# A change to a kernel

A Trainium2 kernel in raw Bass for eight cores. Each change is traced through the code before it is run; then its result is given, and at the end why.

## The inputs

From the reference program:

~~~python
D_MODEL = 1024
BATCH = 8
SEQ = 4096
DEPTH = 1
DEC_BATCH = 8
DEC_SEQ = 64
CHUNK = 64
HEAD_DIM = 64
SSM_WIDTH = D_MODEL // 2
SSM_HEADS = SSM_WIDTH // HEAD_DIM
SSM_GROUPS = 2
D_STATE = 128
CONV_W = 4
CONV_DIM = SSM_WIDTH + 2 * SSM_GROUPS * D_STATE
ATTN_WIDTH = D_MODEL - SSM_WIDTH
ATTN_HEADS = ATTN_WIDTH // HEAD_DIM
KV_HEADS = 2
Q_PER_KV = ATTN_HEADS // KV_HEADS
WINDOW = 128
WIN_CHUNKS = WINDOW // CHUNK
D_FF = 256 * math.ceil(8 * D_MODEL / (3 * 256))
IN_COLS = SSM_WIDTH + CONV_DIM + SSM_HEADS + ATTN_WIDTH + 2 * KV_HEADS * HEAD_DIM
V_COL_START = IN_COLS - KV_HEADS * HEAD_DIM
LN_EPS = 1e-5
RMS_EPS = 1e-5
DEEPNORM_ALPHA = (2.0 * DEPTH) ** 0.25
DEEPNORM_BETA = (8.0 * DEPTH) ** -0.25
def setup_inputs(seed: int = 0) -> dict:
    key = jax.random.key(seed)
    ks = jax.random.split(key, 24)
    f32 = jnp.float32
    def nrm(k, shape, scale):
        return scale * jax.random.normal(k, shape, f32)
    x_prompt = nrm(ks[0], (BATCH, SEQ, D_MODEL), 1.0)
    x_sample = nrm(ks[1], (DEC_BATCH, DEC_SEQ, D_MODEL), 1.0)
    state_conv = nrm(ks[2], (DEPTH, DEC_BATCH, CONV_W - 1, CONV_DIM), 1.0)
    state_ssm = nrm(ks[3], (DEPTH, DEC_BATCH, SSM_HEADS, HEAD_DIM, D_STATE), 0.1)
    cache_k = nrm(ks[4], (DEPTH, DEC_BATCH, WINDOW, KV_HEADS, HEAD_DIM), 1.0)
    cache_v = nrm(ks[5], (DEPTH, DEC_BATCH, WINDOW, KV_HEADS, HEAD_DIM), 1.0)
    w_in = nrm(ks[6], (DEPTH, D_MODEL, IN_COLS), D_MODEL ** -0.5)
    w_in = w_in * jnp.where(jnp.arange(IN_COLS) >= V_COL_START, DEEPNORM_BETA, 1.0).astype(f32)
    conv_w = nrm(ks[7], (DEPTH, CONV_W, CONV_DIM), CONV_W ** -0.5)
    conv_b = nrm(ks[8], (DEPTH, CONV_DIM), 0.01)
    dt0 = jnp.exp(jax.random.uniform(ks[9], (DEPTH, SSM_HEADS), f32, math.log(1e-3), math.log(1e-1)))
    dt_bias = dt0 + jnp.log(-jnp.expm1(-dt0))
    a_log = jnp.log(jax.random.uniform(ks[10], (DEPTH, SSM_HEADS), f32, 1.0, 16.0))
    d_skip = 1.0 + nrm(ks[11], (DEPTH, SSM_HEADS), 0.1)
    ssm_norm_w = 1.0 + nrm(ks[12], (DEPTH, SSM_WIDTH), 0.02)
    attn_sinks = nrm(ks[13], (DEPTH, ATTN_HEADS), 0.5)
    w_out = nrm(ks[14], (DEPTH, D_MODEL, D_MODEL), DEEPNORM_BETA * D_MODEL ** -0.5)
    ln1_g = 1.0 + nrm(ks[15], (DEPTH, D_MODEL), 0.02)
    ln1_b = nrm(ks[16], (DEPTH, D_MODEL), 0.02)
    w_gate = nrm(ks[17], (DEPTH, D_MODEL, D_FF), D_MODEL ** -0.5)
    w_up = nrm(ks[18], (DEPTH, D_MODEL, D_FF), D_MODEL ** -0.5)
    w_down = nrm(ks[19], (DEPTH, D_FF, D_MODEL), DEEPNORM_BETA * D_FF ** -0.5)
    ln2_g = 1.0 + nrm(ks[20], (DEPTH, D_MODEL), 0.02)
    ln2_b = nrm(ks[21], (DEPTH, D_MODEL), 0.02)
    return {'x_prompt': x_prompt, 'x_sample': x_sample, 'state_conv': state_conv, 'state_ssm': state_ssm,
            'cache_k': cache_k, 'cache_v': cache_v, 'w_in': w_in, 'conv_w': conv_w, 'conv_b': conv_b,
            'dt_bias': dt_bias, 'a_log': a_log, 'd_skip': d_skip, 'ssm_norm_w': ssm_norm_w,
            'attn_sinks': attn_sinks, 'w_out': w_out, 'ln1_g': ln1_g, 'ln1_b': ln1_b, 'w_gate': w_gate,
            'w_up': w_up, 'w_down': w_down, 'ln2_g': ln2_g, 'ln2_b': ln2_b}
~~~

## The kernel

This version passes the check below. Parts that the changes do not touch are left out, as marked.

~~~python
import numpy as np
import ml_dtypes
from contextlib import ExitStack
import concourse.bass as bass
import concourse.mybir as mybir
from concourse.bass_utils import run_bass_kernel_spmd
F32 = mybir.dt.float32
BF16 = mybir.dt.bfloat16
F32R = mybir.dt.float32r
AF = mybir.ActivationFunctionType
ALU = mybir.AluOpType
ALPHA = 2.0 ** 0.25
LN_EPS = 1e-5
RMS_EPS = 1e-5
IDF, TRI, MST, ONE, CW, CBI, DTB, ALOG, SNK, TOKM, MHALF = 0, 128, 256, 384, 512, 544, 552, 560, 568, 576, 577
G1C, B1C, DSK, WN, L1G, L1B, L2G, L2B, NCF = 584, 592, 600, 608, 1120, 2144, 3168, 4192, 5216
IDB, BIAS, NCB = 0, 128, 2176
NPC, RING = 43, 6
P_Z, P_Q, P_KV, P_X, P_G, P_D = 0, 2, 4, 5, 9, 31
FIRST = (5, 6, 7, 8, 4, 2, 3, 0, 1)
def interleave(main, side, first=0):
    out, n, done = [], len(main) - first, 0
    for k, item in enumerate(main):
        out.append(item)
        if k >= first:
            due = len(side) * (k - first + 1) // n
            out += side[done:due]
            done = due
    return out + side[done:]
def build(NP=32):
    nc = bass.Bass("TRN2", target_bir_lowering=False)
    TALL = NP * 128
    NT = NP // 4 + 1
    LAST = NT - 1
    NB = [1] + [4] * (NP // 4)
    def g0(t):
        return 4 * t - 3 if t else 0
    def row0(t, b):
        return (4 * (t - 1) + b) * 128
    def din(name, shape, dt=F32):
        return nc.dram_tensor(name, shape, dt, kind="ExternalInput").ap()
    def dout(name, shape, dt=F32):
        return nc.dram_tensor(name, shape, dt, kind="ExternalOutput").ap()
# ... lines 44 to 64 left out
    wscr = nc.dram_tensor("wscr", [NPC, 128, 2048], BF16, kind="Internal").ap()
    wscr_v = [wscr[i].rearrange("p (k c) -> p k c", c=256) for i in range(NPC)]
    es = ExitStack()
    with es:
        def sb(name, shape, dt=F32):
            return es.enter_context(nc.sbuf_tensor("sb_" + name, shape, dt))
        def sem(name):
            return es.enter_context(nc.semaphore(name))
# ... lines 73 to 77 left out
        slots = [sb(f"slot{i}", [128, 8, 256], BF16) for i in range(RING)]
# ... lines 79 to 82 left out
        act_b = sb("act", [128, 22, 512], BF16)
        act_s = sb("act_s", [128, 22, 64], BF16)
# ... lines 85 to 89 left out
        def sample(*dims):
            n, o = int(np.prod(dims)), taken[0]
            taken[0] += n
            ap = free_b[:, o:o + n]
            return ap if len(dims) == 1 else ap.rearrange("p (a b) -> p a b", b=dims[1])
# ... lines 95 to 100 left out
        UPP = sb("up", [128, 8, 512], BF16)
        UQ = sb("uq", [128, 4, 512], BF16)
        UZ = sb("uz", [128, 4, 512], BF16)
# ... lines 104 to 106 left out
        MT = [pre_ld[:, 1024 + 512 * i:1536 + 512 * i].bitcast(BF16).rearrange("p (h l) -> p h l", h=8)
              for i in range(2)]
        L_t = sb("L", [128, 8, 128])
        L = L_t[:]
# ... lines 111 to 120 left out
        S = sb("S", [128, 512])
# ... lines 122 to 129 left out
        PT = [xT[:, 2 * i:2 * i + 2, :] for i in range(2)]
# ... lines 131 to 143 left out
        def ln_small(k):
            return {n_: sb(f"{k}_{n_}", [128, w]) for n_, w in (("st", 12), ("mv", 2), ("ve", 1), ("rstd", 1), ("nmr", 1))}
        ln1 = [ln_small(f"l1{i}") for i in range(5)]
        ln2 = [ln_small(f"l2{i}") for i in range(5)]
        def ix(t, b):
            return b if t else 4
        def nd(t):
            return 5 if t == 1 else 4
        def rows(t, b):
            return hb[t % 2][b] if t else hbS
        def cols(b):
            return slice(b * 128, (b + 1) * 128)
        def x_of(t, kc, b):
            return xT[:, kc, cols(b)] if t else xT_s[:, kc, :]
        def up_of(t, c, b):
            return UPP[:, c, cols(b)] if t else UPP_s[:, c, :]
        def pre_of(t):
            return Upre if t else Upre_s
        def decay_of(t):
            return decay if t else decay_s
        def MT_of(t, par):
            return MT[par] if t else MT_s
        def e_of(t, k, b):
            n8 = nd(t if t else 1) * 8
            o = k * n8 + 8 * ix(t, b)
            return edt[:, o:o + 8]
        banks = [es.enter_context(nc.psum_tensor(f"bank{2 * i}", [128, 1024], F32)) for i in range(4)]
        def bank(k):
            return banks[k // 2][:, k % 2 * 512:(k % 2 + 1) * 512]
        def pair(k):
            return banks[k // 2][:]
        def cfc(off, n):
            return cf[:, off:off + n]
# ... lines 177 to 180 left out
        evac = [sem(f"bank{i}_emptied") for i in range(8)]
        pe_xt, pe_z, pe_zh, pe_q, pe_k, pe_v, pe_kvo, pe_dt, pe_x, pe_tail, pe_ht = map(sem, (
            "pe_xt", "pe_z", "pe_zh", "pe_q", "pe_k", "pe_v", "pe_kvo", "pe_dt", "pe_x", "pe_tail", "pe_ht"))
        pe_cum, pe_sc, pe_pv, pe_fa, pe_seg, pe_ya, pe_st, pe_so, pe_mt, pe_oa, pe_gu, pe_dn, pe_ini, pe_gus, pe_hts = map(sem, (
            "pe_cum", "pe_sc", "pe_pv", "pe_fa", "pe_seg", "pe_ya", "pe_st", "pe_so", "pe_mt", "pe_oa", "pe_gu",
            "pe_dn", "pe_ini", "pe_gus", "pe_hts"))
        act_ab, act_tap, act_silu, act_dt, act_edt, act_sb, act_sq, act_n1, act_n2, act_kvo = map(sem, (
            "act_ab", "act_tap", "act_silu", "act_dt", "act_edt", "act_sb", "act_sq", "act_n1", "act_n2", "act_kvo"))
        dve_init, dve_kvh, dve_hal, dve_halo, dve_cv, dve_dt, dve_dtA, dve_cum, dve_L, dve_xdt, dve_xdte, dve_MT = map(
# ... lines 190 to 201 left out
        d_slot = [sem(f"d_slot{i}") for i in range(RING)]
        d_xb = [sem(f"d_xb{i}") for i in range(4)]
        d_x = [sem(f"d_x{i}") for i in range(4)]
        d_y = [[sem(f"d_y{j}{i}") for i in range(4)] for j in range(2)]
        def chunks(w):
            return 8 if w < P_D or (w - P_D) % 3 < 2 else 6
        def mixer_slots(t):
            blocks = ([(0, 0)] if t == 1 else []) + [(t, b) for b in range(4)]
            slots_ = []
            steps = [("L", 0, None), ("sc", 0, 0), ("ya", 1, None), ("fa", 0, None), ("sc", 0, 1), ("bb", 1, None),
                     ("oa", 2, None), ("seg", 0, None), ("st", 1, None), ("pv", 0, None), ("gn", 1, None),
                     ("MT", 0, None), ("ob", 2, None), ("mt", 1, None)]
            if t == 1:
                steps.insert(2, ("mt", 2, None))
                steps.pop()
            for k in range(len(blocks) + 2):
                s_ = []
                for st, lag, half in steps:
                    if 0 <= k - lag < len(blocks):
                        tt, b = blocks[k - lag]
                        s_.append((st, tt, b if half is None else 2 * b + half))
                        if st == "st" and (tt, b) in ((0, 0), (LAST, 3)):
                            s_.append(("so", tt, 0))
                slots_.append(s_)
            return slots_
        def projections(t):
            out = [("kvh", t, 0)]
            for st, n in (("z", 2), ("q", 2), ("k", 1), ("v", 1), ("dt", 1), ("kvo", 1), ("hal", 1), ("x", 4)):
                if st != "kvo" or t == LAST:
                    out += [(st, t, i) for i in range(n)]
            return out
        def first_projections():
# ... lines 234 to 247 left out
            return out
        def norm2(t):
            return [(t, b) for b in range(4)] + ([(0, 0)] if t == 1 else [])
        ORDER = [("xb", 0, 0), ("xb", 1, 0), ("xt", 0, 0)] + [("xt", 1, c) for c in range(4)]
        left = []
        for t in range(1, NT + 1):
# ... lines 254 to 275 left out
            ORDER += interleave(gu, conv) if gu else conv
            if t + 1 < NT:
                ORDER.append(("xb", t + 1, 0))
            dn = [("dn", t - 1, u) for u in range(8 * nd(t - 1))] if t > 1 else []
            before_stage = {"dtb": 2, "ya": 1, "oa": 1, "pv": 1, "mt": 3}
            xts = [("xt", t + 1, c) for c in range(4)] if t + 1 < NT else []
            if t < NT:
                ms = mixer_slots(t)
# ... lines 284 to 295 left out
                ORDER += interleave(queue[:-2], xts) + queue[-2:] if len(queue) > 2 else xts + queue
                ORDER += last
            else:
                ORDER += dn
        for st in ("la", "lb"):
            ORDER += [(st,) + p for p in norm2(LAST)]
        seq, stage_count = {}, {}
        for item in ORDER:
            stage_count[item[0]] = stage_count.get(item[0], 0) + 1
            seq[item] = stage_count[item[0]]
        def no(st, t, i=0):
            return seq[(st, t, i)]
        LOADS, load_no, slot_sum = [], {}, []
        for it in range(1, NT + 1):
            for t, ws in ((it, range(P_G) if it > 1 else FIRST), (it - 1, range(P_G, NPC))):
                if 1 <= t < NT:
                    for w in ws:
                        n = load_no[(t, w)] = len(LOADS)
                        LOADS.append((t, w))
                        slot_sum.append((slot_sum[n - RING] if n >= RING else 0) + 16 * (n >= P_G + RING))
        def group(w):
            return ((w - P_G) // 2, 2) if w < P_D else (11 + (w - P_D) // 3, 3)
        def slot_of(t, w):
            return load_no[(max(t, 1), w)] % RING
        def piece_here(e, t, w):
            n = load_no[(max(t, 1), w)]
            if n < P_G + RING:
                e.wait_ge(d_first[w], 16 if n < P_G else 32)
            else:
                e.wait_ge(d_slot[n % RING], slot_sum[n])
        def used(t, w):
            if w < 2:
                return pe_z, no("z", t, w)
            if w < 4:
                return pe_q, 2 * no("q", t, w - 2)
            if w == P_KV:
                if t in (1, LAST):
                    return pe_kvo, 1 if t == 1 else 2
                return pe_v, no("v", t)
            if w < P_G:
                return (pe_tail, 4 + w - P_X + 1) if t == LAST else (pe_x, 2 * no("x", t, w - P_X))
            if w < P_D:
                i, up = (w - P_G) // 2, (w - P_G) % 2
                return (pe_gus, 2 * i + 1 + up) if t == 1 else (pe_gu, 4 * no("gu", t, i) - 1 + up)
            return pe_dn, no("dn", t, 2 * ((w - P_D) // 3 * nd(t) + nd(t)) - 1) // 2
        def kbs(gb):
            return [1] if gb == 1 else [0, 1]
        HN, n = {}, 0
        for st, t, i in ORDER:
# ... lines 345 to 349 left out
        EV, BK = {}, {}
        def ev_part(key, less):
            return EV[key][0], EV[key][1] - less
        def sp_program():
# ... lines 354 to 358 left out
            e.dma_start(out=kvtok[:, 128:256], in_=cv_d[:, :]).then_inc(d_ini, 16)
            e.dma_start(out=sbuf_s[:], in_=sinit_d[:, :]).then_inc(d_ini, 16)
            def load(n):
                t, w = LOADS[n]
                e.wait_ge(*used(*LOADS[n - RING]))
                if w < P_G:
                    e.wait_ge(d_store[w], 16)
                elif t == 1:
                    e.wait_ge(d_conv[group(w)[0]], 16 * group(w)[1])
                nk = chunks(w)
                e.dma_start(out=slots[n % RING][:, 0:nk, :], in_=wscr_v[w][:, 0:nk, :]).then_inc(d_slot[n % RING], 16)
            def store(w):
                piece_here(e, 1, w)
                e.dma_start(out=wscr_v[w], in_=slots[slot_of(1, w)][:]).then_inc(d_store[w], 16)
            def load_x(t):
                for b in range(4):
                    if t >= 3:
                        e.wait_ge(d_y[t % 2][b], 16 * ((t - 1) // 2))
                    r0 = row0(t, b)
                    e.dma_start(out=hb[t % 2][b][:], in_=x_d[r0:r0 + 128, :]).then_inc(d_x[b], 16)
# ... lines 379 to 381 left out
            load_x(1)
            e.dma_start(out=cf[:, L1G:], in_=cf_d[:, L1G:]).then_inc(d_rows, 16)
            for n in range(P_G + RING, len(LOADS)):
                t, w = LOADS[n]
                if w == P_D and t + 1 < NT:
                    load_x(t + 1)
                load(n)
            e.wait_ge(d_out, 16 * 2)
# ... lines 390 to 393 left out
            for j in range(2):
                for b in range(4):
                    e.wait_ge(d_y[j][b], 16 * len(range(2 - j, NT, 2)))
        def pool_program():
            e = nc.gpsimd
            def convert(w):
                n = chunks(w) * 256
                e.dma_start(out=wscr[w][:, 0:n], in_=wp_d[w][:, 0:n]).then_inc(d_conv[group(w)[0]], 16)
            def rsqrt(var, s, mine, n):
                e.tensor_scalar(out=s["ve"][:], in0=var, scalar1=LN_EPS, scalar2=None, op0=ALU.add).then_inc(mine, 1)
                e.wait_ge(mine, n + 1)
                e.tensor_tensor(out=s["rstd"][:], in0=s["ve"][:], in1=mhalf, op=ALU.pow).then_inc(mine, 1)
                e.wait_ge(mine, n + 2)
                e.tensor_scalar(out=s["nmr"][:], in0=s["mv"][:, 0:1], scalar1=s["rstd"][:], scalar2=-1.0, op0=ALU.mult,
                                op1=ALU.mult).then_inc(mine, 1)
            def affine(dst, gcol, bcol, mine, n):
                e.tensor_tensor(out=dst[:], in0=dst[:], in1=cfc(gcol, 1024), op=ALU.mult).then_inc(mine, 1)
                e.wait_ge(mine, n + 1)
                e.tensor_tensor(out=dst[:], in0=dst[:], in1=cfc(bcol, 1024), op=ALU.add).then_inc(mine, 1)
            def load_cast(w):
                n = load_no[(1, w)]
                if n >= RING:
                    e.wait_ge(*used(1, LOADS[n - RING][1]))
                    e.wait_ge(d_store[LOADS[n - RING][1]], 16)
                e.dma_start(out=slots[n % RING][:].rearrange("p k c -> p (k c)"), in_=wp_d[w]).then_inc(d_first[w], 16)
            def load_again(n):
                w, old = LOADS[n][1], LOADS[n - RING][1]
                e.wait_ge(*used(1, old))
                e.wait_ge(d_store[old], 16)
                e.wait_ge(d_store[w], 16)
                e.dma_start(out=slots[n % RING][:], in_=wscr_v[w]).then_inc(d_first[w], 16)
            def load_rows(t):
                for b in range(4):
                    r0 = row0(t, b)
                    e.dma_start(out=xb[:, b, :], in_=x_d[r0:r0 + 128, :]).then_inc(d_xb[b], 16)
            l1n, l2n, hn, yn = [0], [0], [0], [0]
            for st, t, i in ORDER:
                gb = g0(t) + i
                if st == "xb":
# ... lines 433 to 435 left out
                    else:
                        if t > 2:
                            e.wait_ge(pe_gu, 4 * no("gu", t - 2, 10))
                        if t != 2:
                            load_rows(t)
# ... lines 441 to 455 left out
                elif st == "gu" and t == 1:
                    if i > 1:
                        e.wait_ge(pe_gu, 4 * no("gu", 1, i - 2))
                    for w in range(P_D + i, P_D + i + 1) if i else range(P_D, P_D + 2):
                        convert(w + (i > 0))
# ... lines 461 to 470 left out
                elif st == "bb":
                    par = gb % 2
                    e.wait_ge(act_sq, 2 * (gb + 1))
                    e.tensor_scalar(out=rms[par][:], in0=rss[par][:], scalar1=1.0 / 256, scalar2=RMS_EPS, op0=ALU.mult,
                                    op1=ALU.add).then_inc(pool_rms, 1)
                    e.wait_ge(pool_rms, 2 * gb + 1)
                    e.tensor_tensor(out=rrs[par][:], in0=rms[par][:], in1=cf[:, MHALF:MHALF + 2],
# ... lines 478 to 505 left out
        def pe_program():
            e = nc.tensor
            def claim(ks, key, n=1):
                for k in ks:
                    if released[k]:
                        e.wait_ge(*released[k])
                emptied[ks[0]] += n
                for k in ks:
                    released[k] = (evac[ks[0]], emptied[ks[0]])
                EV[key], BK[key] = released[ks[0]], ks[0]
                return ks[0]
            rot = {"dense": 0, "pair": 0, "ht": 0, "dn": 0, "gu": 0}
            def dense(key, n=1):
                rot["dense"] += 1
                return bank(claim([rot["dense"] % 4], key, n))
            def two(key, n=1, tail_=False):
                rot["pair"] += 1
                k = 2 + 2 * (rot["pair"] % 3) if not tail_ else 4 + 2 * (rot["pair"] % 2)
                return claim([k, k + 1], key, n)
            e.wait_ge(d_cb, 16)
            for st, t, i in ORDER:
# ... lines 527 to 693 left out
                elif st == "so":
                    e.wait_ge(*EV[("st", t, nb - 1)])
                    k = two(("so", t))
                    for c in range(4):
                        m = e.transpose(bank(k)[:, cols(c)], S[:, cols(c)], ident_f)
                    m.then_inc(pe_so, 1)
                elif st == "mt":
                    e.wait_ge(dve_gn, 2 * no("gn", t, i))
                    e.wait_ge(*EV[("pv", t, i)])
                    k = two(("mt", t, i))
                    pt = bank(k).bitcast(BF16)
                    for c in range(4):
                        e.transpose(pt[:, cols(c)], gn[par][:, cols(c)], ident_b)
                    for c in range(4):
                        m = e.transpose(pt[:, cols(4 + c)], att[par][:, cols(c)], ident_b)
                    m.then_inc(pe_mt, 1)
                elif st == "oa":
                    e.wait_ge(*EV[("mt", t, i)])
                    if gb == 0:
                        e.wait_ge(d_wout, 16)
                    k = two(("oa", t, i), 1, i == 3)
                    for dh in range(2):
                        for kc in range(8):
                            m = e.matmul(bank(k + dh), mix[par][:, kc, :], wout[:, kc, dh * 512:(dh + 1) * 512],
                                         start=kc == 0, stop=kc == 7)
                    m.then_inc(pe_oa, 1)
                elif st == "ht":
                    if i == 0:
# ... lines 722 to 727 left out
                elif st == "hts":
                    rot["ht"] += 1
                    pt = bank(claim([4 + rot["ht"] % 4], ("hts", 0)))
                    for c in range(8):
                        m = e.transpose(pt[:, c * 64:(c + 1) * 64], hbS[0:64, cols(c)], ident_f[0:64, 0:64])
                    m.then_inc(pe_hts, 1)
                elif st == "gu":
                    if i == 0:
# ... lines 736 to 739 left out
                    for jj in range(2):
                        for up in range(2):
# ... lines 742 to 745 left out
                            for kc in range(8):
                                m = e.matmul(pt, sl[:, kc, cols(jj)], hT[:, kc, :], start=kc == 0, stop=kc == 7)
                            m.then_inc(pe_gu, 1)
                    if t == 1:
                        if i == 0:
# ... lines 751 to 753 left out
                        for up in range(2):
                            sl = slots[slot_of(t, P_G + 2 * i + up)]
                            for jj in range(2):
                                o = (2 * up + jj) * 64
                                for kc in range(8):
                                    m = e.matmul(pt[:, o:o + 64], sl[:, kc, cols(jj)], hTs[:, kc, :], start=kc == 0,
                                                 stop=kc == 7)
                            m.then_inc(pe_gus, 1)
                elif st == "dn":
                    u, half = i // 2, i % 2
                    dq, b = u // nd(t), u % nd(t)
                    if i == 0:
                        e.wait_ge(*EV[("gu", t, 21, 1)])
                        if t == 1:
                            e.wait_ge(*EV[("gus", 10)])
                    if b == 0:
                        for fp in range(2 * half, 2 + half):
                            piece_here(e, t, P_D + 3 * dq + fp)
                    if half == 0:
                        rot["dn"] += 1
                        claim([rot["dn"] % 2], ("dn", t, u))
                    pt = bank(BK[("dn", t, u)])
                    for f in range(11 * half, 11 + 11 * half):
                        w_ = slots[slot_of(t, P_D + 3 * dq + f // 8)][:, f % 8, :]
                        if b < 4:
                            m = e.matmul(pt[:, 0:256], act_b[:, f, cols(b)], w_, start=f == 0, stop=f == 21)
                        else:
                            m = e.matmul(pt[0:64, 0:256], act_s[:, f, :], w_, start=f == 0, stop=f == 21)
                    if half:
                        m.then_inc(pe_dn, 1)
        def act_program():
            e = nc.scalar
            e.wait_ge(d_cf, 16)
            e.activation(out=Ab[:], in_=cfc(ALOG, 8), func=AF.Exp).then_inc(act_ab, 1)
            e.activation(out=esink[:], in_=cfc(SNK, 8), func=AF.Exp).then_inc(act_ab, 1)
            for st, t, i in ORDER:
# ... lines 790 to 830 left out
                elif st == "kvo":
# ... lines 832 to 837 left out
                    e.wait_ge(*EV[("kvo", t)])
                    e.nop().then_inc(act_kvo, 1)
                elif st == "x":
                    if i == 0:
# ... lines 842 to 970 left out
        def dve_program():
# ... lines 972 to 986 left out
            def stats(src, s, mine, n):
                for hh in range(2):
                    e.bn_stats(out=s["st"][:, hh * 6:(hh + 1) * 6], in_=src[:, hh * 512:(hh + 1) * 512]).then_inc(mine, 1)
                e.wait_ge(mine, n + 2)
                e.bn_aggr(out=s["mv"][:], in_=s["st"][:]).then_inc(mine, 1)
            for st, t, i in ORDER:
# ... lines 993 to 1144 left out
                    e.tensor_tensor(out=S[:], in0=bank(BK[("st", t, i)]), in1=S[:], op=ALU.add).then_inc(
                        EV[("st", t, i)][0], 1)
# ... lines 1147 to 1155 left out
                elif st == "bb":
                    e.wait_ge(*EV[("ya", t, i)])
                    e.tensor_tensor(out=F1[par][:], in0=F2[par], in1=UZ[:, i, :] if t else UZ_s,
                                    op=ALU.mult).then_inc(dve_g, 1)
                elif st == "gn":
                    e.wait_ge(pool_rms, 2 * (gb + 1))
                    if gb > 1:
                        e.wait_ge(pe_mt, gb - 1)
                    for g in range(2):
                        e.scalar_tensor_tensor(out=gn[par][:, g * 256:(g + 1) * 256],
                                               in0=F1[par][:, g * 256:(g + 1) * 256], scalar=rrs[par][:, g:g + 1],
                                               in1=cf[:, WN + g * 256:WN + (g + 1) * 256], op0=ALU.mult,
                                               op1=ALU.mult).then_inc(dve_gn, 1)
                elif st == "pv":
                    n = 2 * gb
                    e.wait_ge(pe_pv, gb + 1)
                    po = pair(BK[("pv", t, i)]).rearrange("p (h d) -> p h d", h=8)
                    e.tensor_tensor(out=den[:], in0=po[:, :, 64], in1=esink[:], op=ALU.add).then_inc(dve_den, 1)
                    e.wait_ge(dve_den, n + 1)
                    e.reciprocal(out=rcp[:], in_=den[:]).then_inc(dve_den, 1)
                    e.wait_ge(dve_den, n + 2)
                    if gb > 1:
                        e.wait_ge(pe_mt, gb - 1)
                    e.tensor_tensor(out=h3(att[par][:]), in0=po[:, :, 0:64],
                                    in1=rcp[:].unsqueeze(2).broadcast_to([128, 8, 64]), op=ALU.mult).then_inc(
                        EV[("pv", t, i)][0], 1)
                elif st == "oa":
                    e.wait_ge(pe_oa, gb + 1)
                    if t:
                        e.wait_ge(d_x[i], 16 * t)
# ... lines 1186 to 1188 left out
                    e.scalar_tensor_tensor(out=h[:], in0=h[:], scalar=ALPHA, in1=pair(BK[("oa", t, i)]), op0=ALU.mult,
                                           op1=ALU.add).then_inc(EV[("oa", t, i)][0], 1)
                    e.wait_ge(*EV[("oa", t, i)])
                    stats(h, ln1[ix(t, i)], dve_l1, l1n[0])
                    l1n[0] += 3
                elif st == "ht" and i % 2 == 1:
                    e.wait_ge(pe_ht, no("ht", t, i))
                    e.tensor_scalar(out=hT[:, i, :], in0=bank(BK[("ht", t, i)]), scalar1=cf[:, G1C + i:G1C + i + 1],
                                    scalar2=cf[:, B1C + i:B1C + i + 1], op0=ALU.mult,
                                    op1=ALU.add).then_inc(EV[("ht", t, i)][0], 1)
                elif st == "hts":
                    e.wait_ge(pe_hts, 1)
                    e.wait_ge(d_so, 16)
                    ps = bank(BK[("hts", 0)]).rearrange("p (c t) -> p c t", c=8)
                    tmp = sbuf_s[:].rearrange("p (c t) -> p c t", c=8)
                    e.tensor_tensor(out=tmp, in0=ps, in1=cfc(G1C, 8).unsqueeze(2).broadcast_to([128, 8, 64]),
                                    op=ALU.mult).then_inc(EV[("hts", 0)][0], 1)
                    e.wait_ge(*EV[("hts", 0)])
                    e.tensor_tensor(out=hTs[:], in0=tmp, in1=cfc(B1C, 8).unsqueeze(2).broadcast_to([128, 8, 64]),
                                    op=ALU.add).then_inc(dve_hts, 2)
                elif st == "gu":
                    for jj in range(2):
                        j = 2 * i + jj
                        e.wait_ge(pe_gu, 4 * no("gu", t, i) - 2 + 2 * jj)
                        e.wait_ge(*EV[("gu", t, j, 0)])
                        if t == 1 and j == 0:
                            e.wait_ge(d_tail, 16)
                        e.tensor_tensor(out=act_b[:, j, :], in0=sg[jj], in1=bank(BK[("gu", t, j, 1)]),
                                        op=ALU.mult).then_inc(EV[("gu", t, j, 1)][0], 1)
                    if t == 1:
                        e.wait_ge(*ev_part(("gus", i), 1))
                        e.tensor_tensor(out=act_s[:, 2 * i:2 * i + 2, :], in0=sg_s[:],
                                        in1=bank(BK[("gus", i)])[:, 128:256].rearrange("p (a b) -> p a b", a=2),
                                        op=ALU.mult).then_inc(EV[("gus", i)][0], 1)
                elif st == "dn" and i % 2:
                    u = i // 2
                    dq, b = u // nd(t), u % nd(t)
                    e.wait_ge(pe_dn, no("dn", t, i) // 2)
                    if dq == 0:
                        e.wait_ge(pool_h, HN[(t, b) if b < 4 else (0, 0)])
                    h, p1 = (hb[t % 2][b], 128) if b < 4 else (hbS, 64)
                    h = h[0:p1, dq * 256:(dq + 1) * 256]
                    e.scalar_tensor_tensor(out=h, in0=h, scalar=ALPHA, in1=bank(BK[("dn", t, u)])[0:p1, 0:256],
                                           op0=ALU.mult, op1=ALU.add).then_inc(EV[("dn", t, u)][0], 1)
                elif st == "lb" and t == LAST and i % 2 == 0:
                    h = rows(t, i)
                    e.wait_ge(act_n2, no("lb", t, i))
                    e.tensor_tensor(out=h[:], in0=h[:], in1=cfc(L2G, 1024), op=ALU.mult).then_inc(dve_y, 1)
                    e.wait_ge(dve_y, i + 1)
                    e.tensor_tensor(out=h[:], in0=h[:], in1=cfc(L2B, 1024), op=ALU.add).then_inc(dve_y, 1)
                elif st == "la":
                    u = 3 * nd(t) + i if t else 3 * nd(1) + 4
                    e.wait_ge(*EV[("dn", max(t, 1), u)])
                    stats(rows(t, i), ln2[ix(t, i)], dve_l2, l2n[0])
                    l2n[0] += 3
        pe_program()
# ... lines 1245 to 1279 left out
def _pieces(w_in, w_gate, w_up, w_down):
    def cut(a):
        return a.reshape(-1, 128, 256).transpose(1, 0, 2).reshape(128, -1)
    wq = w_in[:, 1544:2056].reshape(1024, 2, 4, 64).transpose(0, 2, 1, 3).reshape(1024, 512)
    wp = np.zeros((NPC, 128, 2048), np.float32)
    for w, c0 in ((0, 0), (1, 256), (4, 2056), (5, 512), (6, 768), (7, 1024), (8, 1280)):
        wp[w] = cut(w_in[:, c0:c0 + 256])
    for j in range(2):
        wp[P_Q + j] = cut(wq[:, j * 256:(j + 1) * 256])
    for i in range(11):
        wp[P_G + 2 * i] = cut(w_gate[:, i * 256:(i + 1) * 256])
        wp[P_G + 2 * i + 1] = cut(w_up[:, i * 256:(i + 1) * 256])
    for dq in range(4):
        for fp in range(3):
            a = cut(w_down[fp * 1024:(fp + 1) * 1024, dq * 256:(dq + 1) * 256])
            wp[P_D + 3 * dq + fp, :, :a.shape[1]] = a
    return wp
_NC_CACHE = {}
def _run(NP, x_prompt, x_sample, state_conv, state_ssm, cache_k, cache_v, w_in, conv_w, conv_b, dt_bias,
         a_log, d_skip, ssm_norm_w, attn_sinks, w_out, ln1_g, ln1_b, w_gate, w_up, w_down, ln2_g, ln2_b):
    f = np.float32
    ncores = x_prompt.shape[0]
    cf, cb = _consts()
    cf[:, CW:CW + 32] = np.asarray(conv_w[0], f).reshape(4, 8, 128).transpose(2, 1, 0).reshape(128, 32)
    cf[:, CBI:CBI + 8] = np.asarray(conv_b[0], f).reshape(8, 128).T
    cf[:, DTB:DTB + 8] = np.broadcast_to(np.asarray(dt_bias[0], f), (128, 8))
    cf[:, ALOG:ALOG + 8] = np.broadcast_to(np.asarray(a_log[0], f), (128, 8))
    cf[:, DSK:DSK + 8] = np.broadcast_to(np.asarray(d_skip[0], f), (128, 8))
    cf[:, WN:WN + 512] = np.broadcast_to(np.asarray(ssm_norm_w[0], f), (128, 512))
    cf[:, L1G:L1G + 1024] = np.broadcast_to(np.asarray(ln1_g[0], f), (128, 1024))
    cf[:, L1B:L1B + 1024] = np.broadcast_to(np.asarray(ln1_b[0], f), (128, 1024))
    cf[:, L2G:L2G + 1024] = np.broadcast_to(np.asarray(ln2_g[0], f), (128, 1024))
    cf[:, L2B:L2B + 1024] = np.broadcast_to(np.asarray(ln2_b[0], f), (128, 1024))
    cf[:, SNK:SNK + 8] = np.broadcast_to(np.asarray(attn_sinks[0], f), (128, 8))
    cf[:, G1C:G1C + 8] = np.asarray(ln1_g[0], f).reshape(8, 128).T
    cf[:, B1C:B1C + 8] = np.asarray(ln1_b[0], f).reshape(8, 128).T
    if NP not in _NC_CACHE:
        _NC_CACHE[NP] = build(NP)
    nc = _NC_CACHE[NP]
    w_in0 = np.asarray(w_in[0], f)
    shared = {"wp": _pieces(w_in0, np.asarray(w_gate[0], f), np.asarray(w_up[0], f), np.asarray(w_down[0], f)),
              "w_out": np.ascontiguousarray(np.asarray(w_out[0], f).reshape(8, 128, 1024).transpose(1, 0, 2)).reshape(128, 8192),
              "w_dt": np.ascontiguousarray(w_in0[:, 1536:1544].reshape(8, 128, 8).transpose(1, 0, 2)).reshape(128, 64),
              "cf": cf, "cb": cb}
    in_maps = []
    for c in range(ncores):
        m = dict(shared)
        m["x"] = np.ascontiguousarray(x_prompt[c], f)
        m["xs"] = np.ascontiguousarray(x_sample[c], f)
        m["halo_s"] = np.ascontiguousarray(np.asarray(state_conv[0, c], f).reshape(3, 8, 128).transpose(2, 1, 0)).reshape(128, 24)
        m["sinit"] = np.ascontiguousarray(np.asarray(state_ssm[0, c], f).reshape(4, 128, 128).transpose(1, 0, 2)).reshape(128, 512)
        m["ck"] = np.ascontiguousarray(np.asarray(cache_k[0, c], f).reshape(128, 128))
        m["cv"] = np.ascontiguousarray(np.asarray(cache_v[0, c], f).reshape(128, 128))
        in_maps.append(m)
    res = run_bass_kernel_spmd(nc, in_maps, core_ids=list(range(ncores)))
    R = res.results
    def ssm(a):
        return np.asarray(a, f).reshape(128, 4, 128).transpose(1, 0, 2).reshape(8, 64, 128)
    y_p = np.stack([np.asarray(r["y"], f) for r in R])
    y_s = np.stack([np.asarray(r["ys"], f) for r in R])
    conv_p = np.stack([np.asarray(r["conv_p"], f) for r in R])[None]
    ssm_p = np.stack([ssm(r["ssm_p"]) for r in R])[None]
    k_p = np.stack([np.asarray(r["k_p"], f).reshape(128, 2, 64) for r in R])[None]
    v_p = np.stack([np.asarray(r["v_p"], f).reshape(128, 2, 64) for r in R])[None]
    conv_s = np.stack([np.asarray(r["conv_s"], f) for r in R])[None]
    ssm_s = np.stack([ssm(r["ssm_s"]) for r in R])[None]
    k_s = np.stack([np.asarray(r["k_s"], f).reshape(128, 2, 64) for r in R])[None]
    v_s = np.stack([np.asarray(r["v_s"], f).reshape(128, 2, 64) for r in R])[None]
    return (y_p, y_s, conv_p, ssm_p, k_p, v_p, conv_s, ssm_s, k_s, v_s)
def kernel(**inputs):
    inputs = {k: np.asarray(v) for k, v in inputs.items()}
    NP = inputs["x_prompt"].shape[1] // 128
    return _run(NP, **inputs)
~~~

## The check

Each version is built for the chip and then run in the instruction-level simulator with its race detector on. The run must end, and the outputs must be finite and agree with the reference within bounds. A version can fail by a data race, a semaphore race, a deadlock, NaN or inf, wrong values, a read of memory that it has not written, or a refusal by the build. The simulator fills memory that was never written with NaN and refuses most reads of bytes that still belong to an earlier tile. The race detector takes semaphore waits and drains, with what follows from them, as order. Queue order serves between TensorE's matmuls and transposes, except in the row-tile case below; on another engine it does not order a compute instruction's write after an earlier compute instruction's read, whatever the distance. It also counts as data races, when nothing orders them, two engines on one PSUM bank and 32-partition quadrant, reads included; two matmuls from different row tiles of one tiling mode into one bank and quadrant; and two Pool instructions in which different Q7 cores both read or both write the same 16 partitions, the cores being counted from each operand's start partition. A wait on an engine's compute instruction covers its earlier compute instructions. Most reads of SBUF or PSUM bytes last written under another tensor's name are refused, padding included.

## Change 1, to the kernel above

~~~diff
--- before.py
+++ after.py
@@ -181,9 +181,9 @@
         evac = [sem(f"bank{i}_emptied") for i in range(8)]
         pe_xt, pe_z, pe_zh, pe_q, pe_k, pe_v, pe_kvo, pe_dt, pe_x, pe_tail, pe_ht = map(sem, (
             "pe_xt", "pe_z", "pe_zh", "pe_q", "pe_k", "pe_v", "pe_kvo", "pe_dt", "pe_x", "pe_tail", "pe_ht"))
-        pe_cum, pe_sc, pe_pv, pe_fa, pe_seg, pe_ya, pe_st, pe_so, pe_mt, pe_oa, pe_gu, pe_dn, pe_ini, pe_gus, pe_hts = map(sem, (
+        pe_cum, pe_sc, pe_pv, pe_fa, pe_seg, pe_ya, pe_st, pe_so, pe_mt, pe_oa, pe_gu, pe_dn, pe_ini, pe_gus, pe_hts, pe_dl = map(sem, (
             "pe_cum", "pe_sc", "pe_pv", "pe_fa", "pe_seg", "pe_ya", "pe_st", "pe_so", "pe_mt", "pe_oa", "pe_gu",
-            "pe_dn", "pe_ini", "pe_gus", "pe_hts"))
+            "pe_dn", "pe_ini", "pe_gus", "pe_hts", "pe_dl"))
         act_ab, act_tap, act_silu, act_dt, act_edt, act_sb, act_sq, act_n1, act_n2, act_kvo = map(sem, (
             "act_ab", "act_tap", "act_silu", "act_dt", "act_edt", "act_sb", "act_sq", "act_n1", "act_n2", "act_kvo"))
         dve_init, dve_kvh, dve_hal, dve_halo, dve_cv, dve_dt, dve_dtA, dve_cum, dve_L, dve_xdt, dve_xdte, dve_MT = map(
@@ -203,8 +203,15 @@
         d_xb = [sem(f"d_xb{i}") for i in range(4)]
         d_x = [sem(f"d_x{i}") for i in range(4)]
         d_y = [[sem(f"d_y{j}{i}") for i in range(4)] for j in range(2)]
-        def chunks(w):
-            return 8 if w < P_D or (w - P_D) % 3 < 2 else 6
+        def columns(w):
+            return 2048 if w < P_D or (w - P_D) % 6 < 5 else 1024
+        def down_items(t):
+            first = [(q // 2, q % 2, fp, 0) for q in range(4) for fp in range(6)]
+            second = [(ps, dh, fp, 1) for ps, dh, fp, _ in first]
+            out = first[:2]
+            for n in range(24):
+                out += [second[n]] + first[n + 2:n + 3]
+            return out + ([(2, dh, fp, 0) for dh in range(2) for fp in range(6)] if t == 1 else [])
         def mixer_slots(t):
             blocks = ([(0, 0)] if t == 1 else []) + [(t, b) for b in range(4)]
             slots_ = []
@@ -276,8 +283,8 @@
             ORDER += interleave(gu, conv) if gu else conv
             if t + 1 < NT:
                 ORDER.append(("xb", t + 1, 0))
-            dn = [("dn", t - 1, u) for u in range(8 * nd(t - 1))] if t > 1 else []
-            before_stage = {"dtb": 2, "ya": 1, "oa": 1, "pv": 1, "mt": 3}
+            dn = [("dn", t - 1, n) for n in range(len(down_items(t - 1)))] if t > 1 else []
+            before_stage = {"dtb": 2, "ya": 2, "oa": 1, "st": 1, "pv": 2, "mt": 4}
             xts = [("xt", t + 1, c) for c in range(4)] if t + 1 < NT else []
             if t < NT:
                 ms = mixer_slots(t)
@@ -296,9 +303,9 @@
                 ORDER += interleave(queue[:-2], xts) + queue[-2:] if len(queue) > 2 else xts + queue
                 ORDER += last
             else:
-                ORDER += dn
+                ORDER += dn[:32] + [(st, LAST, b) for st in ("la", "lb") for b in range(2)] + dn[32:]
         for st in ("la", "lb"):
-            ORDER += [(st,) + p for p in norm2(LAST)]
+            ORDER += [(st, LAST, b) for b in (2, 3)]
         seq, stage_count = {}, {}
         for item in ORDER:
             stage_count[item[0]] = stage_count.get(item[0], 0) + 1
@@ -307,23 +314,36 @@
             return seq[(st, t, i)]
         LOADS, load_no, slot_sum = [], {}, []
         for it in range(1, NT + 1):
-            for t, ws in ((it, range(P_G) if it > 1 else FIRST), (it - 1, range(P_G, NPC))):
+            for t, ws in ((it, range(P_G) if it > 1 else FIRST), (it - 1, range(P_G, NPC)), (it - 1, range(P_D, NPC)),
+                          (it - 1, range(P_D, NPC) if it == 2 else ())):
                 if 1 <= t < NT:
                     for w in ws:
-                        n = load_no[(t, w)] = len(LOADS)
-                        LOADS.append((t, w))
+                        ps = sum((t, w, p) in load_no for p in range(3))
+                        n = load_no[(t, w, ps)] = len(LOADS)
+                        LOADS.append((t, w, ps))
                         slot_sum.append((slot_sum[n - RING] if n >= RING else 0) + 16 * (n >= P_G + RING))
         def group(w):
             return ((w - P_G) // 2, 2) if w < P_D else (11 + (w - P_D) // 3, 3)
-        def slot_of(t, w):
-            return load_no[(max(t, 1), w)] % RING
-        def piece_here(e, t, w):
-            n = load_no[(max(t, 1), w)]
+        def slot_of(t, w, ps=0):
+            return load_no[(max(t, 1), w, ps)] % RING
+        def piece_here(e, t, w, ps=0):
+            n = load_no[(max(t, 1), w, ps)]
             if n < P_G + RING:
                 e.wait_ge(d_first[w], 16 if n < P_G else 32)
             else:
                 e.wait_ge(d_slot[n % RING], slot_sum[n])
-        def used(t, w):
+        DN = [down_items(t) for t in range(NT)]
+        dn_use, dn_done, n_use, n_done = {}, {}, 0, 0
+        for st, t, i in ORDER:
+            if st == "dn":
+                ps, dh, fp, which = DN[t][i]
+                if which or ps == 2:
+                    n_use += 1
+                    dn_use[(t, P_D + 6 * dh + fp, ps)] = n_use
+                if fp == 5:
+                    n_done += 1
+                    dn_done[(t, i)] = n_done
+        def used(t, w, ps=0):
             if w < 2:
                 return pe_z, no("z", t, w)
             if w < 4:
@@ -337,7 +357,7 @@
             if w < P_D:
                 i, up = (w - P_G) // 2, (w - P_G) % 2
                 return (pe_gus, 2 * i + 1 + up) if t == 1 else (pe_gu, 4 * no("gu", t, i) - 1 + up)
-            return pe_dn, no("dn", t, 2 * ((w - P_D) // 3 * nd(t) + nd(t)) - 1) // 2
+            return pe_dl, dn_use[(t, w, ps)]
         def kbs(gb):
             return [1] if gb == 1 else [0, 1]
         HN, n = {}, 0
@@ -359,14 +379,15 @@
             e.dma_start(out=kvtok[:, 128:256], in_=cv_d[:, :]).then_inc(d_ini, 16)
             e.dma_start(out=sbuf_s[:], in_=sinit_d[:, :]).then_inc(d_ini, 16)
             def load(n):
-                t, w = LOADS[n]
+                t, w, _ = LOADS[n]
                 e.wait_ge(*used(*LOADS[n - RING]))
                 if w < P_G:
                     e.wait_ge(d_store[w], 16)
                 elif t == 1:
                     e.wait_ge(d_conv[group(w)[0]], 16 * group(w)[1])
-                nk = chunks(w)
-                e.dma_start(out=slots[n % RING][:, 0:nk, :], in_=wscr_v[w][:, 0:nk, :]).then_inc(d_slot[n % RING], 16)
+                nk = columns(w)
+                e.dma_start(out=slots[n % RING][:].rearrange("p k c -> p (k c)")[:, 0:nk],
+                            in_=wscr[w][:, 0:nk]).then_inc(d_slot[n % RING], 16)
             def store(w):
                 piece_here(e, 1, w)
                 e.dma_start(out=wscr_v[w], in_=slots[slot_of(1, w)][:]).then_inc(d_store[w], 16)
@@ -382,8 +403,8 @@
             load_x(1)
             e.dma_start(out=cf[:, L1G:], in_=cf_d[:, L1G:]).then_inc(d_rows, 16)
             for n in range(P_G + RING, len(LOADS)):
-                t, w = LOADS[n]
-                if w == P_D and t + 1 < NT:
+                t, w, ps = LOADS[n]
+                if w == P_D and ps == 0 and t + 1 < NT:
                     load_x(t + 1)
                 load(n)
             e.wait_ge(d_out, 16 * 2)
@@ -397,7 +418,7 @@
         def pool_program():
             e = nc.gpsimd
             def convert(w):
-                n = chunks(w) * 256
+                n = columns(w)
                 e.dma_start(out=wscr[w][:, 0:n], in_=wp_d[w][:, 0:n]).then_inc(d_conv[group(w)[0]], 16)
             def rsqrt(var, s, mine, n):
                 e.tensor_scalar(out=s["ve"][:], in0=var, scalar1=LN_EPS, scalar2=None, op0=ALU.add).then_inc(mine, 1)
@@ -411,7 +432,7 @@
                 e.wait_ge(mine, n + 1)
                 e.tensor_tensor(out=dst[:], in0=dst[:], in1=cfc(bcol, 1024), op=ALU.add).then_inc(mine, 1)
             def load_cast(w):
-                n = load_no[(1, w)]
+                n = load_no[(1, w, 0)]
                 if n >= RING:
                     e.wait_ge(*used(1, LOADS[n - RING][1]))
                     e.wait_ge(d_store[LOADS[n - RING][1]], 16)
@@ -760,27 +781,25 @@
                                                  stop=kc == 7)
                             m.then_inc(pe_gus, 1)
                 elif st == "dn":
-                    u, half = i // 2, i % 2
-                    dq, b = u // nd(t), u % nd(t)
+                    ps, dh, fp, which = DN[t][i]
                     if i == 0:
                         e.wait_ge(*EV[("gu", t, 21, 1)])
                         if t == 1:
                             e.wait_ge(*EV[("gus", 10)])
-                    if b == 0:
-                        for fp in range(2 * half, 2 + half):
-                            piece_here(e, t, P_D + 3 * dq + fp)
-                    if half == 0:
-                        rot["dn"] += 1
-                        claim([rot["dn"] % 2], ("dn", t, u))
-                    pt = bank(BK[("dn", t, u)])
-                    for f in range(11 * half, 11 + 11 * half):
-                        w_ = slots[slot_of(t, P_D + 3 * dq + f // 8)][:, f % 8, :]
-                        if b < 4:
-                            m = e.matmul(pt[:, 0:256], act_b[:, f, cols(b)], w_, start=f == 0, stop=f == 21)
-                        else:
-                            m = e.matmul(pt[0:64, 0:256], act_s[:, f, :], w_, start=f == 0, stop=f == 21)
-                    if half:
-                        m.then_inc(pe_dn, 1)
+                    if which == 0:
+                        piece_here(e, t, P_D + 6 * dh + fp, ps)
+                    if fp == 0:
+                        claim([which if ps < 2 else dh], ("dn", t, ps, dh, which))
+                    pt = bank(BK[("dn", t, ps, dh, which)])
+                    w_ = slots[slot_of(t, P_D + 6 * dh + fp, ps)][:].rearrange("p k c -> p (k c)")
+                    for f in range(4 * fp, min(4 * fp + 4, 22)):
+                        a = act_s[:, f, :] if ps == 2 else act_b[:, f, cols(2 * ps + which)]
+                        m = e.matmul(pt[0:64] if ps == 2 else pt, a, w_[:, (f - 4 * fp) * 512:(f - 4 * fp + 1) * 512],
+                                     start=f == 0, stop=f == 21)
+                    if which or ps == 2:
+                        m.then_inc(pe_dl, 1)
+                    if fp == 5:
+                        e.nop().then_inc(pe_dn, 1) if which or ps == 2 else m.then_inc(pe_dn, 1)
         def act_program():
             e = nc.scalar
             e.wait_ge(d_cf, 16)
@@ -1220,16 +1239,16 @@
                         e.tensor_tensor(out=act_s[:, 2 * i:2 * i + 2, :], in0=sg_s[:],
                                         in1=bank(BK[("gus", i)])[:, 128:256].rearrange("p (a b) -> p a b", a=2),
                                         op=ALU.mult).then_inc(EV[("gus", i)][0], 1)
-                elif st == "dn" and i % 2:
-                    u = i // 2
-                    dq, b = u // nd(t), u % nd(t)
-                    e.wait_ge(pe_dn, no("dn", t, i) // 2)
-                    if dq == 0:
+                elif st == "dn" and DN[t][i][2] == 5:
+                    ps, dh, _, which = DN[t][i]
+                    b = 2 * ps + which
+                    e.wait_ge(pe_dn, dn_done[(t, i)])
+                    if dh == 0:
                         e.wait_ge(pool_h, HN[(t, b) if b < 4 else (0, 0)])
                     h, p1 = (hb[t % 2][b], 128) if b < 4 else (hbS, 64)
-                    h = h[0:p1, dq * 256:(dq + 1) * 256]
-                    e.scalar_tensor_tensor(out=h, in0=h, scalar=ALPHA, in1=bank(BK[("dn", t, u)])[0:p1, 0:256],
-                                           op0=ALU.mult, op1=ALU.add).then_inc(EV[("dn", t, u)][0], 1)
+                    h = h[0:p1, dh * 512:(dh + 1) * 512]
+                    e.scalar_tensor_tensor(out=h, in0=h, scalar=ALPHA, in1=bank(BK[("dn", t, ps, dh, which)])[0:p1, :],
+                                           op0=ALU.mult, op1=ALU.add).then_inc(EV[("dn", t, ps, dh, which)][0], 1)
                 elif st == "lb" and t == LAST and i % 2 == 0:
                     h = rows(t, i)
                     e.wait_ge(act_n2, no("lb", t, i))
@@ -1237,8 +1256,7 @@
                     e.wait_ge(dve_y, i + 1)
                     e.tensor_tensor(out=h[:], in0=h[:], in1=cfc(L2B, 1024), op=ALU.add).then_inc(dve_y, 1)
                 elif st == "la":
-                    u = 3 * nd(t) + i if t else 3 * nd(1) + 4
-                    e.wait_ge(*EV[("dn", max(t, 1), u)])
+                    e.wait_ge(*EV[("dn", t, i // 2, 1, i % 2) if t else ("dn", 1, 2, 1, 0)])
                     stats(rows(t, i), ln2[ix(t, i)], dve_l2, l2n[0])
                     l2n[0] += 3
         pe_program()
@@ -1289,10 +1307,11 @@
     for i in range(11):
         wp[P_G + 2 * i] = cut(w_gate[:, i * 256:(i + 1) * 256])
         wp[P_G + 2 * i + 1] = cut(w_up[:, i * 256:(i + 1) * 256])
-    for dq in range(4):
-        for fp in range(3):
-            a = cut(w_down[fp * 1024:(fp + 1) * 1024, dq * 256:(dq + 1) * 256])
-            wp[P_D + 3 * dq + fp, :, :a.shape[1]] = a
+    for dh in range(2):
+        for fp in range(6):
+            a = w_down[fp * 512:(fp + 1) * 512, dh * 512:(dh + 1) * 512]
+            a = a.reshape(-1, 128, 512).transpose(1, 0, 2).reshape(128, -1)
+            wp[P_D + 6 * dh + fp, :, :a.shape[1]] = a
     return wp
 _NC_CACHE = {}
 def _run(NP, x_prompt, x_sample, state_conv, state_ssm, cache_k, cache_v, w_in, conv_w, conv_b, dt_bias,
~~~

### Trace

1. Hunks in order.
 - New semaphore `pe_dl`.
 - `columns(w)` replaces `chunks(w)`; `down_items(t)` lists the down-projection items.
 - `ORDER`: `dn` length and `before_stage` change; the last tile's `la`/`lb` are split around `dn[32:]`.
 - `LOADS` and `load_no` gain a pass index `ps`; `slot_of`, `piece_here` and `used` take it; tables `DN`, `dn_use` and `dn_done` appear.
 - SP `load`: flat slot view, three-field unpack, `load_x` only at `ps == 0`.
 - Pool `convert` and `load_cast`: new names and keys.
 - PE `dn`: 512-column groups in banks 0 and 1, with increments of `pe_dl` and `pe_dn`.
 - DVE `dn` and `la`: new keys and 512-wide halves.
 - `_pieces`: new packing of `w_down`.

2. Weight packing. D_FF = 256·11 = 2816, so there are 22 row blocks of 128. Piece `P_D + 6*dh + fp` holds rows 512·fp onward: four blocks for fp 0 to 4 (2048 columns) and two for fp 5 (1024). `columns` returns 1024 exactly when `(w - P_D) % 6 == 5`. PE reads f = 4fp up to `min(4*fp + 4, 22)` at column `(f - 4*fp) * 512`; at fp 5 this is f = 20, 21, columns 0 to 1023. Twelve pieces, w = 31 to 42, fit NPC = 43. Convert and load move the same `columns(w)`, so no unconverted byte is read.

3. Conversion counts. Group 11 + (w−31)//3 still has three members in each of 11 to 14. The `gu` loop for t == 1 converts 31 and 32 at i = 0, then 31+i+1 up to 42 at i = 10. Each group reaches 48, the value `load` waits for.

4. `down_items` by hand. `first` has 24 items: q0 (ps0, dh0, fp 0–5), q1 (ps0, dh1), q2 and q3 (ps1). The list is first0, first1, second0, first2, second1, first3, and so on. Item 2+2n is second[n] up to n = 22 at index 46, then second[23] at 47. Tile 1 adds 12 items with ps = 2, making 60. `before_stage` now sums to 12 where it was 8.

5. Banks. first0 claims bank 0 and second0 bank 1. first5 closes bank 0; second4 follows, then first6 claims bank 0 and waits for the DVE evacuation of first5. That evacuation comes earlier in `ORDER` and needs only `pe_dn` and earlier work, so no cycle forms. second5 closes bank 1 and second6 reclaims it after DVE. For ps = 2, dh0 reclaims bank 0 and dh1 bank 1, through `released`. A group fills one bank: 512 fp32, `start` at f = 0. Two open groups lie in different banks, so neither `first_mm` clears the other's bits.

6. Could another stage claim bank 0 or 1 while a group is open? That PE wait could be met only by an evacuation whose matmuls come later on PE, a deadlock. `two` rotates through pairs 2, 4 and 6, and `ht`/`hts` use 4 to 7. Users of `dense` (banks 0 to 3) are in left-out lines. For tile 1, twelve ps2 items may remain, with `xt` items interleaved. The printed lines neither show `xt` using `dense` nor exclude it. This remains an open risk rather than a finding.

7. Ring. LOADS for each `it` append 31–42 a second time, and a third at it == 2. Counting existing keys gives ps 0, 1, 2, in the PE's order of first use. Load n waits for `used(*LOADS[n - RING])`. At steady state first[n+2] needs a load whose slot was freed by second[n−4], already issued earlier on PE, so the lag of two fits in six slots. ps2 uses each piece once and increments `pe_dl` once. `dn_use` counts the same items in `ORDER` that increment `pe_dl`, so the values agree: item second0 gives 1, second23 gives 24, ps2 gives 25 to 36, and tile 2 begins at 37.

8. Slot reuse. The second item reads the slot last and carries `m.then_inc(pe_dl, 1)`; its wait covers the first item's matmuls, since the Trainium skill's PSUM page says MATMULs complete in program order. `piece_here` is called when `which == 0`, before both readers. `slot_sum` follows the load number, not the weight number, so repeated passes raise `d_slot` correctly, with one load in flight per slot.

9. Is the `pe_dn` signal valid? For which = 0 in ps < 2 the last matmul increments it. Otherwise the last matmul increments `pe_dl`, followed by `e.nop().then_inc(pe_dn, 1)`. The PSUM page warns that a nop is a sequencer instruction whose increment may fire while the matmul is in flight, so on silicon DVE could read bank 1 early. The given check orders differently: queue order serves between TensorE instructions, and a wait on an engine's compute instruction covers its earlier compute instructions. Matmul to nop is queue order; nop to DVE is `e.wait_ge(pe_dn, dn_done[(t, i)])`. Under those rules the read is ordered. Whether the simulator lets the nop overtake the matmul is not printed, so this remains the largest risk.

10. Values of `pe_dn`. Closures occur at first5, second5, first11, second11 and so on; both PE and `dn_done` enumerate `ORDER`. All increments come from PE in that order, so each wait has one intended increment under step 9's rule.

11. DVE. `b = 2 * ps + which` gives 0 to 3, and 4 for ps2, hence `hbS` with 64 partitions. Halves dh0 and dh1 cover 1024 columns once each, so ALPHA is applied once per element. The `pool_h` wait at dh == 0 precedes dh == 1 on the same queue. The operands are one PSUM input and one SBUF input, legal on VectorE.

12. `la`. It waits for the dh = 1 evacuation, the last of that block; since in-order closures put dh0 earlier on DVE, both halves are covered. (0,0) uses key `("dn", 1, 2, 1, 0)`, which PE creates before DVE is built.

13. Tail. With 48 items, `dn[:32]` ends at index 31 = first[16], after second11 at index 24, so ps0 is complete for both blocks. `la`/`lb` for blocks 0 and 1 follow, then the rest, then blocks 2 and 3. DVE `lb` at i = 0 expects `dve_y` 1 and at i = 2 expects 3, matching two increments each. DVE's wait on `act_n2` there needs ACT and Pool work on blocks 0 and 1, none of it dependent on later `dn` items in printed lines.

14. `act_b` reuse. DVE rewrites it in the next `gu` only after a `pe_gu` wait, which covers earlier PE `dn` matmuls. At item 0 PE waits for the last `gu`, and for `gus` 10 when t == 1, so `act_s` is written.

15. Weighing. Packing, counts, slots, banks and norms close. The riskiest new access is DVE's read of a group signalled by the nop; it closes on `e.wait_ge(pe_dn, dn_done[(t, i)])` with TensorE queue order under the stated rules. Should that not count, a data race on bank 1 would come first; the unseen `xt` banks are second. The forecast is a pass, with moderate confidence.

Verdict before the run: it passes the check (chance of passing: 60 in 100).

### Result

The version failed with a data race.

~~~text
PsumBankConflict: PSUM bank conflict (core 0): DVE READ(bank0) and the earlier PE WRITE(bank0) both use PSUM bank 1, partitions 0-31, and nothing orders them: the earlier instruction is PE instruction #1941 and engine DVE is only synchronized with PE instructions through #1935.
Prior Instruction I-2446 :  PE Matmult out=[dt.float32@bank0_set+512:[[1024, 128], [1, 512]]] in=[dt.bfloat16@sb_slot3_set+512:[[2048, 128], [1, 512]], dt.bfloat16@sb_act_set+10880:[[11264, 128], [1, 128]]] start_tensor_calc=False stop_tensor_calc=True tile_size=(128, 128) tile_position=(0, 0)  update:S[pe_dl]++1
Current Instruction I-17036 : DVE TensorScalarPtr out=[dt.float32@sb_hb11_set:[[1024, 128], [1, 512]]] in=[dt.float32@sb_hb11_set:[[1024, 128], [1, 512]], 1.189207115002721, dt.float32@bank0_set+512:[[1024, 128], [1, 512]]] op0=AluOpType.mult reverse0=False op1=AluOpType.add reverse1=False apply_transpose=False is_tensor_scalar_addr=False is_scalar_tensor_tensor=True is_tensor_tensor_scan=False negate_second_output=False  update:S[bank1_emptied]++1
~~~

## Trying a fix

Step 9 named this fault. PE instruction #1941 updates `pe_dl`, whereas DVE I-17036 reads bank 1 behind the nop's `pe_dn` count, and DVE is synchronized with PE only through #1935. DVE must wait on the closing matmul's own increment; a second PE wait would serve but stall PE.

~~~diff
--- before.py
+++ after.py
@@ -342,6 +342,7 @@
                     dn_use[(t, P_D + 6 * dh + fp, ps)] = n_use
                 if fp == 5:
-                    n_done += 1
-                    dn_done[(t, i)] = n_done
+                    own = not which and ps < 2
+                    n_done += own
+                    dn_done[(t, i)] = (pe_dn, n_done) if own else (pe_dl, n_use)
         def used(t, w, ps=0):
             if w < 2:
@@ -799,6 +800,6 @@
                     if which or ps == 2:
                         m.then_inc(pe_dl, 1)
-                    if fp == 5:
-                        e.nop().then_inc(pe_dn, 1) if which or ps == 2 else m.then_inc(pe_dn, 1)
+                    elif fp == 5:
+                        m.then_inc(pe_dn, 1)
         def act_program():
             e = nc.scalar
@@ -1243,5 +1244,5 @@
                     ps, dh, _, which = DN[t][i]
                     b = 2 * ps + which
-                    e.wait_ge(pe_dn, dn_done[(t, i)])
+                    e.wait_ge(*dn_done[(t, i)])
                     if dh == 0:
                         e.wait_ge(pool_h, HN[(t, b) if b < 4 else (0, 0)])
~~~

Every closing matmul now carries the increment that DVE awaits: `pe_dn` for `which == 0` in the first two passes, `pe_dl` otherwise. `n_use` is raised before it is recorded, so second5 gives 6 and the last `ps == 2` item 36. Both counts rise in PE order. A left-out reader of `pe_dn` would see smaller counts, and a later fault in the split norms or the banks may have been hidden; a pass is more likely. Chance of passing: 82 in 100.

The patched version passed the check.

The run confirms that the race in bank 1 is gone and that no second fault stood behind it; the patched version was not run on a chip. The patch cures the fault and adds no wait: DVE's one wait per group stays and only its semaphore and count change. It takes back no part of the change.

## Why change 1 failed

The rule is on the Trainium skill's PSUM page: a nop is a sequencer instruction, and the sequencer waits only until earlier ones are dispatched, so its increment is no completion signal. On a chip the read can meet the write and raise `PSUM_COLLISION`, mostly with wrong data. Before the change `m.then_inc(pe_dn, 1)` put each count on the group's last matmul.

The trace in hindsight. Step 9 went wrong. It quoted the nop line and the page's warning, then closed the access with "Matmul to nop is queue order". The check's sentence on queue order speaks of TensorE instructions on the engine, and a nop runs on the sequencer. The kernel's `e.nop().then_inc(act_kvo, 1)` has `e.wait_ge(*EV[("kvo", t)])` just before it; the new PE nop had no such completion wait.

Step 10 rested on the same assumption when it said that each `pe_dn` wait has one intended increment. For first5 it holds, because first6's `claim` waits for DVE. At the end of a tile's first 48 items first23 is followed by second22, second23 and the nop with no new claim of bank 0 or 1, so that nop could fire before first23's increment (not run).

Step 15 made the wrong line the closing one, though it named the right access and bank. The other risk it named, banks 0 and 1 under left-out stages, did not appear as a fault, and the patched version keeps those claims. The recounts in steps 3, 7 and 13 hold.

To carry over. When a change puts a semaphore increment on a nop after an engine instruction such as a matmul, check whether a completion wait or an explicit drain stands before the nop. If neither does, the increment does not order a reader after that instruction; put the increment on the instruction itself or on a drain, or put a completion wait or an explicit drain before the nop.
